# A change to a kernel

A Trainium2 kernel in Tile for eight cores. Each change is traced through the code before it is run; then its result is given, and at the end why.

## The inputs

From the reference program:

~~~python
D_MODEL = 1024
BATCH = 1
SEQ = 256
DEPTH = 2
CTX_LEN = 256
GRID_W = 64
N_MIXERS = 2
N_HEADS = 8
HEAD_DIM = 64
V_DIM = 2 * HEAD_DIM
QK_WIDTH = N_HEADS * 2 * HEAD_DIM
V_WIDTH = N_HEADS * V_DIM
ROPE_THETA = 10000.0
ROPE_PAIRS = HEAD_DIM // 4
N_FOURIER_GROUPS = 4
FOURIER_GROUP = D_MODEL // N_FOURIER_GROUPS
D_FF = 2816
N_MOD = 9
Q_BLOCK = 128
EPS = 1e-6
N_ATTN_LAYERS = (DEPTH + N_MIXERS - 1) // N_MIXERS
N_FOURIER_LAYERS = DEPTH // N_MIXERS
kernel_name = "hybrid_diffattn_fnet_macaron_dit_block"
_drawn_inputs = setup_float32
def setup_float32(seed: int = 0) -> dict:
    key = jax.random.key(0)
    ks = jax.random.split(key, 24)
    nrm = jax.random.normal
    f32 = jnp.float32
    NA, NF = N_ATTN_LAYERS, N_FOURIER_LAYERS
    return {
        "x": nrm(ks[0], (BATCH, SEQ, D_MODEL), f32),
        "c": nrm(ks[1], (BATCH, D_MODEL), f32),
        "ctx": nrm(ks[2], (BATCH, CTX_LEN, D_MODEL), f32),
        "c_ctx": nrm(ks[3], (D_MODEL,), f32),
        "norm_g": 1.0 + 0.05 * nrm(ks[4], (DEPTH, 3, D_MODEL), f32),
        "w_mod": 0.5 * nrm(ks[5], (DEPTH, D_MODEL, N_MOD * D_MODEL), f32) * D_MODEL ** -0.5,
        "b_mod": 0.01 * nrm(ks[6], (DEPTH, N_MOD * D_MODEL), f32),
        "ffn1_w_gu": nrm(ks[7], (DEPTH, D_MODEL, 2 * D_FF), f32) * D_MODEL ** -0.5,
        "ffn1_w_d": nrm(ks[8], (DEPTH, D_FF, D_MODEL), f32) * D_FF ** -0.5,
        "ffn2_w_gu": nrm(ks[9], (DEPTH, D_MODEL, 2 * D_FF), f32) * D_MODEL ** -0.5,
        "ffn2_w_d": nrm(ks[10], (DEPTH, D_FF, D_MODEL), f32) * D_FF ** -0.5,
        "attn_w_qkv": nrm(ks[11], (NA, D_MODEL, 2 * QK_WIDTH + V_WIDTH), f32) * D_MODEL ** -0.5,
        "attn_w_o": nrm(ks[12], (NA, V_WIDTH, D_MODEL), f32) * V_WIDTH ** -0.5,
        "attn_q_g": 1.0 + 0.05 * nrm(ks[13], (NA, HEAD_DIM), f32),
        "attn_k_g": 1.0 + 0.05 * nrm(ks[14], (NA, HEAD_DIM), f32),
        "attn_lam_q1": 0.1 * nrm(ks[15], (NA, HEAD_DIM), f32),
        "attn_lam_k1": 0.1 * nrm(ks[16], (NA, HEAD_DIM), f32),
        "attn_lam_q2": 0.1 * nrm(ks[17], (NA, HEAD_DIM), f32),
        "attn_lam_k2": 0.1 * nrm(ks[18], (NA, HEAD_DIM), f32),
        "attn_sub_g": 1.0 + 0.05 * nrm(ks[19], (NA, V_DIM), f32),
        "fourier_w": nrm(ks[20], (NF, D_MODEL, D_MODEL), f32) * D_MODEL ** -0.5,
    }
def setup_float32(seed=0):
    import zlib
    import numpy as np
    out = dict(_drawn_inputs(seed))
    spreads = {}
    factors = {'norm_g': 2.694,
     'b_mod': 3.318,
     'attn_q_g': 8.0,
     'attn_k_g': 8.0,
     'attn_lam_q1': 6.559,
     'attn_lam_k1': 8.0,
     'attn_lam_q2': 6.974,
     'attn_lam_k2': 8.0,
     'attn_sub_g': 4.837}
    for name, (base, spread) in spreads.items():
        noise = np.random.default_rng([zlib.crc32(name.encode()), seed]).standard_normal(out[name].shape)
        drawn = base * np.exp(spread * noise) if base else spread * noise
        out[name] = __import__('jax').numpy.asarray(drawn.astype(out[name].dtype))
    for name, factor in factors.items():
        out[name] = (out[name] * factor).astype(out[name].dtype)
    return out
def setup_inputs():
    return {k: jnp.asarray(v).astype(jnp.bfloat16) for k, v in setup_float32(0).items()}
~~~

## The kernel

This version passes the check below.

~~~python
import math
import numpy as np
import ml_dtypes
import concourse.bass as bass
from concourse import mybir
A8 = ("core_a", "core_b", "hbm")
ALU = mybir.AluOpType
AF = mybir.ActivationFunctionType
AX = mybir.AxisListType
F32, F16, BF, I32 = mybir.dt.float32, mybir.dt.float16, mybir.dt.bfloat16, mybir.dt.int32
GRP = [list(range(8))]
FF = 352
MT = ((0, 128), (128, 128), (256, 96))
def input_shard_spec():
    return {
        "c": (None, A8),
        "c_ctx": (A8,),
        "w_mod": (None, A8, None),
        "ffn1_w_d": (None, A8, None),
        "ffn2_w_d": (None, A8, None),
        "attn_w_o": (None, A8, None),
        "fourier_w": (None, None, A8),
    }
def _consts():
    n = np.arange(256)
    ang = 2 * np.pi * np.outer(n, n) / 256
    C = (np.cos(ang) / 16).reshape(2, 128, 256).transpose(1, 0, 2).reshape(128, 512)
    S = (np.sin(ang) / 16).reshape(2, 128, 256).transpose(1, 0, 2).reshape(128, 512)
    ident = np.eye(128)
    perm = np.zeros((128, 128))
    for p in range(128):
        perm[p ^ 16, p] = 1.0
    k16 = np.concatenate([ident, perm, C, S, -S], axis=1).astype(np.float16)
    blk = np.kron(np.eye(2), np.ones((64, 64))) / 64
    kbf = np.concatenate([ident, blk, np.full((128, 128), 1 / 1024), np.full((128, 128), 1 / 128)], axis=1)
    kbf = kbf.astype(ml_dtypes.bfloat16)
    rows = np.repeat(np.arange(4, dtype=np.float32), 64)
    cols = np.tile(np.arange(64, dtype=np.float32), 4)
    inv = (10000.0 ** (-(np.arange(16, dtype=np.float32) / 16))).astype(np.float32)
    a = np.concatenate([rows[:, None] * inv, cols[:, None] * inv], axis=-1).reshape(256, 2, 16)
    cos, sin = np.cos(a), np.sin(a)
    ct = np.zeros((128, 256), np.float32)
    st = np.zeros((128, 256), np.float32)
    for p in range(128):
        ax, hh, i = (p // 32) % 2, (p // 16) % 2, p % 16
        ct[p] = cos[:, ax, i]
        st[p] = sin[:, ax, i] * (-1.0 if hh == 0 else 1.0)
    kf = np.concatenate([ct, st], axis=1).astype(np.float32)
    return k16, kbf, kf
def kernel(tc, ins, outs):
    nc = tc.nc
    V, S, P, T, Y = nc.vector, nc.scalar, nc.gpsimd, nc.tensor, nc.sync
    ET = mybir.EngineType
    NOSYNC = mybir.DependencyInfo(mybir.DependencyClass.NoSync, mybir.DependencyReason.DATA)
    SYNC = mybir.DependencyInfo(mybir.DependencyClass.Sync, mybir.DependencyReason.DATA)
    c16, cbf, cf = _consts()
    d16, dbf, dfl = nc.inline_tensor(c16, name="k16"), nc.inline_tensor(cbf, name="kbf"), nc.inline_tensor(cf, name="kfl")
    pid = Y.partition_id()
    with tc.sbuf_pool(name="sb", bufs=1) as sb, tc.sbuf_pool(name="wk", bufs=2) as wk, tc.psum_pool(name="ps", bufs=1) as ps, tc.manual_schedule(engines={ET.PE, ET.Activation, ET.DVE, ET.SP, ET.Pool}):
        def bank(tag, bufs, dt=F32):
            return ps.tile([128, 512] if dt == F32 else [128, 1024], dt, tag=tag, bufs=bufs, name=tag)
        def gu_bank(dt=F32):
            return bank("gu", 3, dt)
        def dn_bank(dt=F32):
            return bank("dn", 3, dt)
        def sm_bank(dt=F32):
            return bank("sm", 2, dt)
        MW = {"m0": 32, "m1": 64, "m2": 24, "m3": 72}
        order = "m0 m1 p0 p1 h0 r0 p0 h1 r1 p1 m2 h0 r0 h1 r1 p0 p1 h0 h1 r0 m3 r1 p0 h0 r0 p1 h1 p0 r1 h0 r0 p1 h1 r1 f h0 h1 r0 r1 p0 o0 p1 o1".split()
        loads = []
        paced = [False]
        def ld(out, in_, after=None):
            i = Y.dma_start(out=out, in_=in_)
            if paced[0]:
                tc.add_manual_dep(i.ins, loads[-2].ins.name, SYNC, reason="pace")
            if after is not None:
                tc.add_manual_dep(i.ins, after.ins.name, SYNC, reason="pace")
            loads.append(i)
            return i
        craw = sb.tile([128, 2], BF, name="craw")
        wm0 = sb.tile([128, 9216], BF, tag="wm", name="wm0")
        k16 = sb.tile([128, 1792], F16, name="k16s")
        kbf = sb.tile([128, 512], BF, name="kbfs")
        kfl = sb.tile([128, 512], F32, name="kfls")
        id16, perm16 = k16[:, 0:128], k16[:, 128:256]
        idbf, blk64, on1024, on128 = kbf[:, 0:128], kbf[:, 128:256], kbf[:, 256:384], kbf[:, 384:512]
        xt = [wk.tile([128, 1024], BF, tag="rv", bufs=4, name=f"xt{g}") for g in range(4)]
        xo = sb.tile([64, 1024], BF, name="xo")
        bm = sb.tile([72, 2, 128], BF, name="bm")
        ng = sb.tile([48, 128], BF, name="ng")
        tok = [ins["ctx"][0][0:128, :], ins["ctx"][0][128:256, :], ins["x"][0][0:128, :], ins["x"][0][128:256, :]]
        wgu, wd = {}, {}
        def ld_gu(l, f, parts=1):
            w = sb.tile([128, 8, 2, FF], BF, name=f"wgu{l}{f}")
            wgu[l, f] = w
            n = 8 // parts
            out = []
            for j in range(2):
                src = ins[f"ffn{f}_w_gu"][l][:, bass.ds(pid * FF + j * 2816, FF)].rearrange("(k p) f -> p k f", p=128)
                for q in range(parts):
                    out.append(lambda o=w[:, q * n:(q + 1) * n, j, :], s=src[:, q * n:(q + 1) * n, :], **kw: ld(o, s, **kw))
            return out
        def ld_d(l, f):
            w = sb.tile([128, 3, 1024], BF, name=f"wd{l}{f}")
            ld(w[:, 0:2, :], ins[f"ffn{f}_w_d"][l][0:256, :].rearrange("(k p) f -> p k f", p=128))
            ld(w[0:96, 2, :], ins[f"ffn{f}_w_d"][l][256:352, :])
            wd[l, f] = w
        S.dma_start(out=craw[:, 0:1], in_=ins["c"][0].rearrange("(p o) -> p o", o=1))
        S.dma_start(out=craw[:, 1:2], in_=ins["c_ctx"].rearrange("(p o) -> p o", o=1))
        ld(xt[0][:], tok[0])
        ld(k16[:, 0:256], d16[:, 0:256])
        ld(wm0[:, 0:2048], ins["w_mod"][0][:, 0:2048])
        ld(kbf[:], dbf[:, :])
        ld(ng[:], ins["norm_g"].rearrange("l j (a p) -> (l j a) p", p=128))
        ld(bm[:], ins["b_mod"].rearrange("l (b p) -> b l p", p=128))
        ld(xt[1][:], tok[1])
        gu01 = ld_gu(0, 1, 2)
        gu01[0]()
        eps = sb.tile([128, 1], F32, name="eps")
        V.memset(eps[:], 1e-6)
        mhalf = sb.tile([128, 1], F32, name="mhalf")
        V.memset(mhalf[:], -0.5)
        ones1 = sb.tile([1, 128], F32, name="ones1")
        V.memset(ones1[:], 1.0)
        wz = sb.tile([128, 128], F16, name="wz")
        V.memset(wz[:], 0.0)
        def warm(n, tile):
            for _ in range(n):
                T.matmul(tile[:, 0:128], lhsT=wz[:], rhs=wz[:], start=True, stop=True)
        def rsqrt(out, v, w, name):
            t = wk.tile([128, w], F32, tag=f"rs_t{w}", name=name + "t")
            u = wk.tile([128, w], F32, tag=f"rs_u{w}", name=name + "u")
            V.tensor_scalar(out.bitcast(I32), v.bitcast(I32), -0.5, float(0x5F1FFFF9), ALU.mult, ALU.add)
            yield
            V.tensor_tensor(t[:], out, out, ALU.mult)
            yield
            V.scalar_tensor_tensor(u[:], t[:], -0.703952253, v, ALU.mult, ALU.mult)
            yield
            V.scalar_tensor_tensor(out, u[:], 0.703952253 * 2.38924456, out, ALU.add, ALU.mult)
            yield
            V.tensor_tensor(t[:], out, out, ALU.mult)
            yield
            V.scalar_tensor_tensor(u[:], t[:], -0.5, v, ALU.mult, ALU.mult)
            yield
            V.scalar_tensor_tensor(out, u[:], 1.5, out, ALU.add, ALU.mult)
        def run(*gens):
            gens = list(gens)
            while gens:
                for g in list(gens):
                    if next(g, StopIteration) is StopIteration:
                        gens.remove(g)
        def late(g, n):
            for _ in range(n):
                yield
            yield from g
        opened = []
        def out_tile(kind):
            c = kind[0]
            if c == "p":
                return wk.tile([128, 8, 128], F16, tag="rv", bufs=4, name="rv")
            if c == "h":
                return wk.tile([128, 8, 8, 16], F16, tag="hall", bufs=4, name="hall")
            if c == "r":
                return wk.tile([128, 8, 16], F32, tag="rb", bufs=4, name="rb")
            if c == "m":
                return sb.tile([128, 8, MW[kind]], F32, name="mr" + kind)
            if c == "f":
                return sb.tile([128, 8, 2, 16], F16, name="fr")
            return wk.tile([128, 1024], BF, tag="xr", name="oall")
        def view(kind, t):
            if kind[0] == "h":
                return t[:].rearrange("p r a t -> p r (a t)")
            if kind[0] == "f":
                return t[:].rearrange("p a h t -> p a (h t)")
            return t[:]
        def open_next():
            if not order or opened:
                return
            kind = order.pop(0)
            t = out_tile(kind)
            o = view(kind, t)
            cm = tc.collective(replica_groups=GRP, shared_outs=[o], sems=1, stream=kind)
            opened.append((kind, t, o, cm, cm.__enter__()))
        def exchange(kind, in_):
            open_next()
            k2, t, o, cm, cc = opened.pop()
            assert k2 == kind, (k2, kind)
            c = kind[0]
            pat = dict(rearrange="R p S f -> S p R f") if c in "pf" else dict(repeat="R p f -> S (R p) f" if c == "o" else "R p f -> S p R f")
            inc = cc.remote_dma_broadcast_einops(o, in_, remote_sem=cc.sems[0], **pat)
            cc.wait_inc(cc.sems[0], inc, acquire=[o])
            cm.__exit__(None, None, None)
            open_next()
            return t
        wms = [wm0]
        cs = sb.tile([128, 2], F16, name="cs")
        S.activation(cs[:], craw[:], AF.Silu)
        cop = {}
        def mods_partial(l, b0, b1, nv, name, stream):
            n = b1 - b0
            pm = sm_bank()
            for b in range(b0, b1):
                T.matmul(pm[:, (b - b0) * nv:(b - b0 + 1) * nv], lhsT=wms[l][:, b * 128:(b + 1) * 128], rhs=cs[:, 0:nv], start=True, stop=True)
            mine = sb.tile([128, n * nv], F32, name=name + "p")
            cop[name] = V.tensor_copy(mine[:], pm[:, 0:n * nv])
            return exchange(stream, mine[:])
        bt = sb.tile([128, 2, 72], F32, name="bt")
        gt = sb.tile([128, 2, 3, 8], F32, name="gt")
        md = {(0, 0): sb.tile([128, 9, 8], F32, name="md00"), (0, 1): sb.tile([128, 9, 8], F32, name="md01"), (1, 0): sb.tile([128, 9, 8], F32, name="md10")}
        md16 = {}
        coef = {}
        def mods_finish(l, every, b0, b1, nv):
            n = b1 - b0
            tot = sb.tile([128, n * nv], F32, name=f"mt{l}{b0}")
            V.tensor_reduce(tot[:], every[:].rearrange("p r f -> p f r"), AX.X, ALU.add)
            for v in reversed(range(nv)):
                V.tensor_tensor(md[l, v][:].rearrange("p k a -> p (k a)")[:, b0:b1], tot[:].rearrange("p (n v) -> p n v", v=nv)[:, :, v], bt[:, l, b0:b1], ALU.add)
        def mod_ab(l, v, j):
            a = sb.tile([128, 8], F32, name=f"ca{l}{v}{j}")
            V.scalar_tensor_tensor(a[:], md[l, v][:, 3 * j + 1, :], 1.0, gt[:, l, j, :], ALU.add, ALU.mult)
            coef[l, v, j] = (a, md[l, v][:, 3 * j, :])
        def mod_b16(l, j, vs):
            t = sb.tile([128, 8, len(vs)], F16, name=f"sh{l}{j}")
            for i, v in enumerate(vs):
                V.tensor_scalar(t[:, :, i], md[l, v][:, 3 * j, :], 16.0 if (l, j) == (1, 1) else 1.0, None, ALU.mult)
            md16[l, j] = t
        def mod_gate(l, v, j):
            if j == 1:
                coef[l, v, "g", j] = md[l, v][:, 5, :]
            else:
                g = sb.tile([128, 8], F32, name=f"cg{l}{v}{j}")
                V.tensor_scalar(g[:], md[l, v][:, 3 * j + 2, :], 8.0, None, ALU.mult)
                coef[l, v, "g", j] = g[:]
        ss = [sb.tile([128, 1], F32, name=f"ss{g}") for g in range(4)]
        r0 = [sb.tile([128, 1], F32, name=f"r0{g}") for g in range(4)]
        xT = {}
        def stat(g, eng):
            junk = wk.tile([128, 1024], F16, tag="junk", name="junk")
            if eng is S:
                S.activation(junk[:], xt[g][:], AF.Square, scale=1 / 32, accum_out=ss[g][:])
            else:
                V.scalar_tensor_tensor(junk[:], xt[g][:], 1 / 1024, xt[g][:], ALU.mult, ALU.mult, accum_out=ss[g][:])
            if g == 0:
                V.tensor_scalar(ss[g][:], ss[g][:], 1e-6, None, ALU.add)
                run(rsqrt(r0[g][:], ss[g][:], 1, "r0n"))
            else:
                P.tensor_scalar(ss[g][:], ss[g][:], 1e-6, None, ALU.add)
                P.tensor_tensor(r0[g][:], ss[g][:], mhalf[:], ALU.pow)
        def xnorm(g, split=False):
            xr = wk.tile([128, 1024], F16, tag="xr", name="xr")
            V.tensor_scalar(xr[:], xt[g][:], r0[g][:], None, ALU.mult)
            pxs = [dn_bank(F16), dn_bank(F16)] if split else [dn_bank(F16)] * 2
            for a in range(8):
                T.transpose(pxs[a // 4][:, a * 128:(a + 1) * 128], xr[:, a * 128:(a + 1) * 128], id16)
            xT[g] = pxs
        h0 = [wk.tile([128, 8, 8, 16], F16, tag="hall", bufs=4, name=f"h0{g}").rearrange("p r a t -> p (r a t)").rearrange("p (a q) -> p a q", a=8) for g in range(4)]
        def h0_evac(g, eng):
            a_, b_ = coef[0, 1 if g < 2 else 0, 0]
            for a in KO:
                src = xT[g][a // 4][:, a * 128:(a + 1) * 128]
                if eng is V or (eng is None and a < 4):
                    V.tensor_scalar(h0[g][:, a, :], src, a_[:, a:a + 1], b_[:, a:a + 1], ALU.mult, ALU.add)
                else:
                    S.activation(h0[g][:, a, :], src, AF.Identity, bias=b_[:, a:a + 1], scale=a_[:, a:a + 1])
        KO = (0, 4, 1, 5, 2, 6, 3, 7)
        wp = gu_bank()
        warm(30, wp)
        stat(0, V)
        m00 = mods_partial(0, 0, 16, 2, "m00", "m0")
        xnorm(0, True)
        pb = sm_bank(BF)
        T.transpose(pb[:, 144:192], ng[:], idbf[0:48, 0:48])
        for l in range(2):
            T.transpose(pb[:, l * 72:(l + 1) * 72], bm[:, l, :], idbf[0:72, 0:72])
        V.tensor_copy(gt[:].rearrange("p l j a -> p (l j a)"), pb[:, 144:192])
        V.tensor_copy(bt[:].rearrange("p l b -> p (l b)"), pb[:, 0:144])
        stat(1, S)
        gu01[1](after=cop["m00"])
        gu01[2]()
        gu01[3]()
        ld(xt[2][:], tok[2])
        ld(wm0[:, 2048:4096], ins["w_mod"][0][:, 2048:4096])
        ld(wm0[:, 4096:6144], ins["w_mod"][0][:, 4096:6144])
        ld(xt[3][:], tok[3])
        ld_d(0, 1)
        for g in range(4):
            ld(xo[g * 16:(g + 1) * 16, :], (ins["ctx"][0] if g < 2 else ins["x"][0])[bass.ds(pid * 16 + (g % 2) * 128, 16), :])
        wq = sb.tile([128, 8, 3, 128], BF, name="wq")
        def loads_2(after):
          for j in (1, 2, 0):
            ld(wq[:, :, j, :], ins["attn_w_qkv"][0][:, bass.ds(pid * 128 + j * 1024, 128)].rearrange("(k p) f -> p k f", p=128), after=after if j == 1 else None)
          for j_, nm in enumerate(("attn_q_g", "attn_k_g")):
            for hf in range(2):
                Y.dma_start(out=qkg[hf * 64:(hf + 1) * 64, j_:j_ + 1], in_=ins[nm][0].rearrange("(p o) -> p o", o=1))
          ld(kfl[:], dfl[:, :])
          ld(wm0[:, 6144:9216], ins["w_mod"][0][:, 6144:9216])
          Y.dma_start(out=sg[:], in_=ins["attn_sub_g"][0].rearrange("(p o) -> p o", o=1))
          for j_, nm in enumerate(("attn_lam_q1", "attn_lam_k1", "attn_lam_q2", "attn_lam_k2")):
            Y.dma_start(out=lamv[:, j_, :], in_=ins[nm][:, :])
          ld(wo[:], ins["attn_w_o"][0])
          paced[0] = True
        qkg = sb.tile([128, 2], BF, name="qkg")
        sg = sb.tile([128, 1], BF, name="sg")
        lamv = sb.tile([1, 4, 64], BF, name="lamv")
        wo = sb.tile([128, 1024], BF, name="wo")
        def late_loads(after):
            gu = ld_gu(0, 2, 2)
            gu[0](after=after)
            for i in gu[1:]:
                i()
            ld_d(0, 2)
            ld(k16[:, 256:1792], d16[:, 256:1792])
            ld(wf[:], ins["fourier_w"][0].rearrange("(g k p) f -> p g k f", g=4, p=128))
            wm1 = sb.tile([128, 9216], BF, tag="wm", name="wm1")
            wms.append(wm1)
            for j in range(6):
                ld(wm1[:, j * 1536:(j + 1) * 1536], ins["w_mod"][1][:, j * 1536:(j + 1) * 1536])
            for i in ld_gu(1, 1, 2):
                i()
            ld_d(1, 1)
            for i in ld_gu(1, 2, 2):
                i()
            ld_d(1, 2)
        wf = sb.tile([128, 4, 2, 128], BF, name="wf")
        warm(20, wp)
        mods_finish(0, m00, 0, 16, 2)
        mod_ab(0, 1, 0)
        h0_evac(0, None)
        xnorm(1)
        mod_ab(0, 0, 0)
        h0_evac(1, V)
        def gu_tile(act, mi, rhs, l, f, rb=None):
            m0, mw = MT[mi]
            pg = gu_bank()
            for j in range(2):
                for i, k in enumerate(KO):
                    T.matmul(pg[0:mw, j * 128:(j + 1) * 128], lhsT=wgu[l, f][:, k, j, m0:m0 + mw], rhs=rhs(k), start=(i == 0), stop=(i == 7))
            sl = wk.tile([128, 128], F32, tag="sl", bufs=3, name="sl")
            if rb is None:
                S.activation(sl[0:mw, :], pg[0:mw, 0:128], AF.Silu)
                V.scalar_tensor_tensor(act[0:mw, mi, :], pg[0:mw, 128:256], 0.0625, sl[0:mw, :], ALU.mult, ALU.mult)
            else:
                r, bg = rb
                gr = wk.tile([128, 2, 128], F32, tag="gr", bufs=3, name="gr")
                V.tensor_tensor(gr[0:mw, 0, :], pg[0:mw, 0:128], r[0:mw], ALU.mult)
                S.activation(sl[0:mw, :], gr[0:mw, 0, :], AF.Silu, bias=bg[0:mw, mi:mi + 1])
                V.scalar_tensor_tensor(gr[0:mw, 1, :], pg[0:mw, 128:256], 0.0625, r[0:mw], ALU.mult, ALU.mult)
                return lambda: V.scalar_tensor_tensor(act[0:mw, mi, :], gr[0:mw, 1, :], bg[0:mw, 3 + mi:4 + mi], sl[0:mw, :], ALU.add, ALU.mult)
        def ffn_gu(rhs, l, f, rb=None, between=()):
            act = wk.tile([128, 3, 128], F16, tag="act", bufs=3, name="act")
            between = list(between)
            pend = None
            for mi in range(3):
                p2 = gu_tile(act, mi, rhs, l, f, rb)
                if pend is not None:
                    pend()
                pend = p2
                if between:
                    b = between.pop(0)
                    if b is not None:
                        b()
            if pend is not None:
                pend()
            return act
        def ffn_bias(l, f, j):
            pm = sm_bank()
            for jj in range(2):
                for mi, (m0, mw) in enumerate(MT):
                    c = jj * 3 + mi
                    for k in range(8):
                        T.matmul(pm[0:mw, c:c + 1], lhsT=wgu[l, f][:, k, jj, m0:m0 + mw], rhs=md16[l, j][:, k, :], start=(k == 0), stop=(k == 7))
            t = sb.tile([128, 6], F32, name=f"gb{l}{f}")
            for c0, c1, mw in ((0, 2, 128), (2, 3, 96), (3, 5, 128), (5, 6, 96)):
                V.tensor_scalar(t[0:mw, c0:c1], pm[0:mw, c0:c1], 1.0 if c0 < 3 else 0.0625, None, ALU.mult)
            return t
        def down(act, w, kts, gate, stream, mid=None):
            part = wk.tile([128, 8, 8, 16], F16, tag="part", bufs=3, name="part")
            pds = [dn_bank(), dn_bank()]
            n = len(kts)
            early = [(h, i) for h in range(2) for i in range(n - 1)]
            for h, i in early + [(0, n - 1), (1, n - 1)]:
                mi, mw = kts[i]
                if i == n - 1 and h == 0 and mid is not None:
                    mid()
                for q in range(4):
                    T.matmul(pds[h][:, q * 128:(q + 1) * 128], lhsT=w(mi, mw, h * 4 + q), rhs=act(mi, mw), start=(i == 0 and q == 0), stop=(i == n - 1 and q == 3))
            for a in range(4):
                S.activation(part[:, :, a, :], pds[0][:, a * 128:(a + 1) * 128].rearrange("p (s t) -> p s t", s=8), AF.Identity, scale=gate[:, a:a + 1])
            V.tensor_tensor(part[:].rearrange("p s a t -> p a s t")[:, 4:8], pds[1][:].rearrange("p (a s t) -> p a s t", a=4, s=8), gate[:, 4:8, None, None].to_broadcast([128, 4, 8, 16]), ALU.mult)
            return exchange("p" + stream, part[:].rearrange("p s a t -> p s (a t)"))
        def ffn_down(act, l, f, gate, stream, mid=None):
            return down(lambda mi, mw: act[0:mw, mi, :], lambda mi, mw, a: wd[l, f][0:mw, mi, a * 128:(a + 1) * 128], [(i, m[1]) for i, m in enumerate(MT)], gate, stream, mid)
        def resid_sum(rv, xr):
            psu = sm_bank()
            for r in range(8):
                T.matmul(psu[:, 0:128], lhsT=id16, rhs=rv[:, r, :], start=(r == 0), stop=(r == 7))
            return V.tensor_tensor(xr[:].rearrange("p a t -> p (a t)"), xr[:].rearrange("p a t -> p (a t)"), psu[:, 0:128], ALU.add)
        def norm_send(xr, a_, stream):
            xa = wk.tile([128, 8, 16], F16, tag="xa", bufs=3, name="xa")
            V.tensor_tensor(xa[:], xr[:], a_[:, :, None].to_broadcast([128, 8, 16]), ALU.mult)
            sq = wk.tile([128, 8, 16], BF, tag="sq", bufs=3, name="sq")
            S.activation(sq[:], xr[:], AF.Square)
            h = exchange("h" + stream, xa[:].rearrange("p a t -> p (a t)"))
            return h, sq
        def norm_rms(sq, stream, out, lnexp):
            pm = sm_bank()
            for a in range(8):
                T.matmul(pm[:, 0:16], lhsT=on1024, rhs=sq[:, a, :], start=(a == 0), stop=(a == 7))
            rr = wk.tile([128, 16], F32, tag="rr", bufs=3, name="rr")
            if lnexp:
                S.activation(rr[:], pm[:, 0:16], AF.Ln, bias=eps[:])
                last["rr"] = S.activation(rr[:], rr[:], AF.Exp, scale=-0.5)
                rb = exchange("r" + stream, rr[:])
                out.append(rb[:].rearrange("p r t -> p (r t)"))
                return
            yield
            vv = wk.tile([128, 16], F32, tag="vv", bufs=3, name="vv")
            V.tensor_scalar(vv[:], pm[:, 0:16], 1e-6, None, ALU.add)
            yield from rsqrt(rr[:], vv[:], 16, "nr")
            rb = exchange("r" + stream, rr[:])
            out.append(rb[:].rearrange("p r t -> p (r t)"))
        st = ("0", "1")
        acts = [None] * 4
        hA, rA, sqs = [None] * 4, [None] * 4, [None] * 4
        def n1(g, j, l=0):
            v = 1 if g < 2 else 0
            resid_sum(rvs[g], xres[g])
            hA[g], sqs[g] = norm_send(xres[g], coef[l, v, j][0], st[g % 2])
        last = {}
        def n2g(g):
            o = []
            yield from norm_rms(sqs[g], st[g % 2], o, False)
            rA[g] = o[0]
        def n2(g, lnexp=False):
            o = []
            run(norm_rms(sqs[g], st[g % 2], o, lnexp))
            rA[g] = o[0]
        rvs = [None] * 4
        xres = []
        def own_rows():
            po = sm_bank(BF)
            for a in range(8):
                T.transpose(po[:, a * 64:(a + 1) * 64], xo[:, a * 128:(a + 1) * 128], idbf[0:64, 0:64])
            for g in range(4):
                t = sb.tile([128, 8, 16], F32, name=f"xres{g}")
                V.tensor_copy(t[:], po[:, 0:512].rearrange("p (a q) -> p a q", a=8)[:, :, g * 16:(g + 1) * 16])
                xres.append(t)
        mm = {}
        def m01_send():
            mm["01"] = mods_partial(0, 16, 48, 2, "m01", "m1")
        stat(2, S)
        acts[0] = ffn_gu(lambda k: h0[0][:, k, :], 0, 1)
        xnorm(2)
        acts[1] = ffn_gu(lambda k: h0[1][:, k, :], 0, 1, between=(lambda: (h0_evac(2, V), m01_send(), loads_2(cop["m01"])), lambda: stat(3, S), None))
        xnorm(3)
        acts[2] = ffn_gu(lambda k: h0[2][:, k, :], 0, 1, between=(lambda: h0_evac(3, S), None, own_rows))
        mods_finish(0, mm["01"], 16, 48, 2)
        for v in (1, 0):
            mod_gate(0, v, 0)
            mod_ab(0, v, 1)
        mod_gate(0, 0, 1)
        mod_b16(0, 1, (0, 1))
        rvs[0] = ffn_down(acts[0], 0, 1, coef[0, 1, "g", 0], st[0])
        acts[3] = ffn_gu(lambda k: h0[3][:, k, :], 0, 1)
        S.preload_act_table_set("natural_log_exp_and_others")
        rvs[1] = ffn_down(acts[1], 0, 1, coef[0, 1, "g", 0], st[1])
        n1(0, 1)
        gf = sb.tile([128, 2, 2], F32, name="gf")
        qkg16 = sb.tile([128, 2], F16, name="qkg16")
        V.tensor_copy(qkg16[:], qkg[:])
        pgx = sm_bank()
        T.matmul(pgx[:, 0:2], lhsT=id16, rhs=qkg16[:], start=True, stop=True)
        T.matmul(pgx[:, 2:4], lhsT=perm16, rhs=qkg16[:], start=True, stop=True)
        V.tensor_copy(gf[:].rearrange("p s j -> p (s j)"), pgx[:, 0:4])
        V.tensor_scalar(gf[:, :, 0], gf[:, :, 0], 0.125, None, ALU.mult)
        ctab = sb.tile([128, 2, 2, 256], F32, name="ctab")
        for s in range(2):
            for j in range(2):
                V.tensor_scalar(ctab[:, s, j, :], kfl[:, s * 256:(s + 1) * 256], gf[:, s, j:j + 1], None, ALU.mult)
        rvs[2] = ffn_down(acts[2], 0, 1, coef[0, 0, "g", 0], st[0], lambda: n2(0, True))
        n1(1, 1)
        rvs[3] = ffn_down(acts[3], 0, 1, coef[0, 0, "g", 0], st[1], lambda: n2(1, True))
        m02 = mods_partial(0, 48, 72, 1, "m02", "m2")
        gb = {}
        qb_ = sb.tile([128, 3, 2], F32, name="qkvb")
        pm = sm_bank()
        for j in range(3):
            for k in range(8):
                T.matmul(pm[:, j * 2:j * 2 + 2], lhsT=wq[:, k, j, :], rhs=md16[0, 1][:, k, :], start=(k == 0), stop=(k == 7))
        V.tensor_copy(qb_[:].rearrange("p j v -> p (j v)"), pm[:, 0:6])
        lp = sb.tile([1, 2, 64], F32, name="lp")
        V.tensor_tensor(lp[:], lamv[:, 0::2, :], lamv[:, 1::2, :], ALU.mult)
        ls = sb.tile([1, 2], F32, name="ls")
        V.tensor_reduce(ls[:], lp[:], AX.X, ALU.add)
        le = sb.tile([1, 2], F32, name="le")
        S.activation(le[:], ls[:], AF.Exp)
        nl = sb.tile([1, 1], F32, name="nl")
        V.scalar_tensor_tensor(nl[:], le[:, 1:2], -0.2, le[:, 0:1], ALU.add, ALU.subtract)
        sgs = sb.tile([128, 1], F32, name="sgs")
        V.tensor_scalar(sgs[:], sg[:], 0.8, None, ALU.mult)
        qk = sb.tile([128, 2, 256], F16, name="qk")
        kc = sb.tile([128, 256], F16, name="kc")
        vtok = sb.tile([128, 4, 128], F16, name="vtok")
        def proj(g):
            pk = dn_bank()
            js = (1, 2) if g < 2 else (0, 1, 2)
            for j in js:
                for k in range(8):
                    T.matmul(pk[:, j * 128:(j + 1) * 128], lhsT=wq[:, k, j, :], rhs=hA[g][:, :, k, :], start=(k == 0), stop=(k == 7))
            return pk
        def qkv(g, pk):
            v = 1 if g < 2 else 0
            n0 = 1 if g < 2 else 0
            nn = 2 - n0
            t0 = (g % 2) * 128
            W = nn * 128
            raw = wk.tile([128, 3, 128], F32, tag="raw", name="raw")
            V.tensor_tensor(raw[:, n0:3, :], pk[:, n0 * 128:384].rearrange("p (j t) -> p j t", t=128), rA[g][:, None, :].to_broadcast([128, 3 - n0, 128]), ALU.mult)
            yield
            r16 = wk.tile([128, 2, 128], F16, tag="r16", name="r16")
            sq = wk.tile([128, 2, 128], BF, tag="hsq", name="hsq")
            for j in range(n0, 2):
                S.activation(sq[:, j, :], raw[:, j, :], AF.Square, bias=qb_[:, j, v:v + 1])
            V.tensor_tensor(r16[:, n0:2, :], raw[:, n0:2, :], qb_[:, n0:2, v:v + 1].to_broadcast([128, nn, 128]), ALU.add)
            if g >= 2:
                psw = gu_bank()
                T.matmul(psw[:, 0:256], lhsT=perm16, rhs=r16[:].rearrange("p j t -> p (j t)"), start=True, stop=True)
            pm = sm_bank()
            T.matmul(pm[:, 0:W], lhsT=blk64, rhs=sq[:, n0:2, :].rearrange("p j t -> p (j t)"), start=True, stop=True)
            yield
            r = wk.tile([128, 2, 128], F32, tag="hr", name="hr")
            rf = r[:, n0:2, :].rearrange("p j t -> p (j t)")
            S.activation(rf, pm[:, 0:W], AF.Ln, bias=eps[:])
            S.activation(rf, rf, AF.Exp, scale=-0.5)
            if g >= 2:
                m1 = wk.tile([128, 2, 128], F32, tag="m1", name="m1")
                m2 = wk.tile([128, 2, 128], F32, tag="m2", name="m2")
                V.tensor_tensor(m1[:], r16[:], ctab[:, 0, :, t0:t0 + 128], ALU.mult)
                V.tensor_tensor(m2[:], psw[:, 0:256].rearrange("p (j t) -> p j t", j=2), ctab[:, 1, :, t0:t0 + 128], ALU.mult)
                V.tensor_tensor(m1[:], m1[:], m2[:], ALU.add)
                V.tensor_tensor(qk[:, :, t0:t0 + 128], m1[:], r[:], ALU.mult)
            else:
                V.scalar_tensor_tensor(kc[:, t0:t0 + 128], r16[:, 1, :], gf[:, 0, 1:2], r[:, 1, :], ALU.mult, ALU.mult)
            yield
            vT = wk.tile([128, 128], F16, tag="vT", name="vT")
            S.activation(vT[:], raw[:, 2, :], AF.Identity, bias=qb_[:, 2, v:v + 1])
            pv = sm_bank(F16)
            T.transpose(pv[:, 0:128], vT[:], id16)
            S.copy(vtok[:, g, :], pv[:, 0:128])
        n1(2, 1)
        pks = [proj(0)]
        n2(2, True)
        n1(3, 1)
        pks.append(proj(1))
        n2(3, True)
        late_loads(last["rr"])
        pks.append(proj(2))
        run(qkv(0, pks[0]), late(qkv(1, pks[1]), 1))
        pks.append(proj(3))
        run(qkv(2, pks[2]), late(qkv(3, pks[3]), 1))
        pnl = sm_bank()
        T.matmul(pnl[:, 0:1], lhsT=ones1[:], rhs=nl[:], start=True, stop=True)
        nlam = sb.tile([128, 1], F32, name="nlam")
        V.tensor_copy(nlam[:], pnl[:, 0:1])
        es, rz = {}, {}
        def scores(qb, c):
            pS = gu_bank()
            q_ = qk[c * 64:(c + 1) * 64, 0, qb * 128:(qb + 1) * 128]
            T.matmul(pS[:, 0:256], lhsT=q_, rhs=kc[c * 64:(c + 1) * 64, :], start=True, stop=True)
            T.matmul(pS[:, 256:512], lhsT=q_, rhs=qk[c * 64:(c + 1) * 64, 1, :], start=True, stop=True)
            nm = wk.tile([128, 1], F32, tag="nm", bufs=4, name="nm")
            V.tensor_reduce(nm[:], pS[:], AX.X, ALU.max, negate=True)
            yield
            e = wk.tile([128, 512], F16, tag="e", bufs=4, name="e")
            z = wk.tile([128, 1], F32, tag="z", bufs=4, name="z")
            S.activation(e[:], pS[:], AF.Exp, bias=nm[:], accum_out=z[:])
            yield
            r = wk.tile([128, 1], F32, tag="rz", bufs=4, name="rz")
            V.reciprocal(r[:], z[:])
            if c == 1:
                V.tensor_tensor(r[:], r[:], nlam[:], ALU.mult)
                V.tensor_scalar(e[:], e[:], r[:], None, ALU.mult)
            es[qb, c], rz[qb, c] = e, r
        on = {}
        def attend(qb):
            am = wk.tile([128, 512], F16, tag="am", name="am")
            V.scalar_tensor_tensor(am[:], es[qb, 0][:], rz[qb, 0][:], es[qb, 1][:], ALU.mult, ALU.add)
            yield
            pT = sm_bank(F16)
            for kb in range(4):
                T.transpose(pT[:, kb * 128:(kb + 1) * 128], am[:, kb * 128:(kb + 1) * 128], id16)
            aT = wk.tile([128, 512], F16, tag="aT", name="aT")
            if qb == 0:
                S.copy(aT[:], pT[:, 0:512])
            else:
                V.tensor_copy(aT[:], pT[:, 0:512])
            yield
            pO = dn_bank()
            for kb in range(4):
                T.matmul(pO[:, 0:128], lhsT=vtok[:, kb, :], rhs=aT[:, kb * 128:(kb + 1) * 128], start=(kb == 0), stop=(kb == 3))
            osq = wk.tile([128, 128], BF, tag="osq", name="osq")
            S.activation(osq[:], pO[:, 0:128], AF.Square)
            yield
            pm = sm_bank()
            T.matmul(pm[:, 0:128], lhsT=on128, rhs=osq[:], start=True, stop=True)
            ro = wk.tile([128, 128], F32, tag="ro", name="ro")
            S.activation(ro[:], pm[:, 0:128], AF.Ln, bias=eps[:])
            S.activation(ro[:], ro[:], AF.Exp, scale=-0.5)
            yield
            t = wk.tile([128, 128], F16, tag="on", name="on")
            V.scalar_tensor_tensor(t[:], pO[:, 0:128], sgs[:], ro[:], ALU.mult, ALU.mult)
            on[qb] = t
            rvs[2 + qb] = down(lambda mi, mw: on[qb][:], lambda mi, mw, a: wo[:, a * 128:(a + 1) * 128], [(0, 128)], coef[0, 0, "g", 1], st[qb])
        def both(a, b, c):
            run(a, b)
            yield
            yield from c
        run(scores(0, 0), late(scores(0, 1), 0), late(scores(1, 0), 1), late(scores(1, 1), 1))
        run(attend(0), attend(1))
        mods_finish(0, m02, 48, 72, 1)
        mod_ab(0, 0, 2)
        mod_gate(0, 0, 2)
        mod_b16(0, 2, (0,))
        gb[0, 2] = ffn_bias(0, 2, 2)
        S.preload_act_table(AF.Silu)
        def ffn_layer(l, f, gate, bias, nxt, pre=(None, None, None), post=(), mid=()):
            h2 = hA[2]
            a0 = ffn_gu(lambda k: h2[:, :, k, :], l, f, (rA[2], bias), between=pre[:3])
            g3 = n2g(3) if pre[0] is None and pre[2] is not None else None
            rvs[2] = ffn_down(a0, l, f, gate, st[0], (lambda: next(g3)) if g3 else None)
            if g3:
                run(g3)
            h3, r3 = hA[3], rA[3]
            if nxt is not None:
                bt_ = (None, lambda: n1(2, nxt[1], nxt[0]), lambda: n2(2))
            else:
                bt_ = (None, None, lambda: final(0))
            a1 = ffn_gu(lambda k: h3[:, :, k, :], l, f, (r3, bias), between=bt_)
            for m in post:
                m()
            rvs[3] = ffn_down(a1, l, f, gate, st[1])
            for m in mid:
                m()
        def final(i):
            resid_sum(rvs[2 + i], xres[2 + i])
            xb = wk.tile([128, 8, 16], BF, tag="xb", name="xb")
            V.tensor_copy(xb[:], xres[2 + i][:])
            pt = sm_bank(BF)
            for a in range(8):
                T.transpose(pt[0:16, a * 128:(a + 1) * 128], xb[:, a, :], idbf)
            ot = wk.tile([16, 1024], BF, tag="junk", name="ot")
            V.tensor_copy(ot[:], pt[0:16, :])
            oall = exchange("o" + st[i], ot[:])
            Y.dma_start(out=outs[0][0][i * 128:(i + 1) * 128, :], in_=oall[:])
        pq = sb.tile([128, 8, 2, 128], F16, name="pq")
        def fold(s):
            for mt in range(2):
                pp = dn_bank()
                for kt in range(2):
                    o = 256 + s * 512 + kt * 256 + mt * 128
                    T.matmul(pp[:].rearrange("p (g f) -> p g f", g=4), lhsT=k16[:, o:o + 128], rhs=wf[:, :, kt, :], start=(kt == 0), stop=(kt == 1))
                if mt == 0:
                    V.tensor_copy(pq[:, mt::2, s, :], pp[:].rearrange("p (g f) -> p g f", g=4))
                else:
                    S.copy(pq[:, mt::2, s, :], pp[:].rearrange("p (g f) -> p g f", g=4))
        fold(0)
        n1(2, 2)
        fold(1)
        n1(3, 2)
        n2(2)
        m1 = mods_partial(1, 0, 72, 1, "m1", "m3")
        def mods1_fin():
            mods_finish(1, m1, 0, 72, 1)
            for j in range(3):
                mod_ab(1, 0, j)
                mod_gate(1, 0, j)
                mod_b16(1, j, (0,))
        def bias(l, f, j):
            def go():
                gb[l, f] = ffn_bias(l, f, j)
            return go
        ffn_layer(0, 2, coef[0, 0, "g", 2], gb[0, 2], (1, 0), pre=(lambda: n2(3), None, mods1_fin), post=(bias(1, 1, 0),))
        ffn_layer(1, 1, coef[1, 0, "g", 0], gb[1, 1], (1, 1), pre=(None, None, lambda: n1(3, 0, 1)))
        pf = dn_bank()
        for i in range(2):
            g = 2 + i
            if i == 1:
                n1(3, 1, 1)
                g3 = n2g(3)
                run(g3)
            hc = wk.tile([128, 8, 128], F16, tag="hc", name="hc")
            hv = hA[g][:].rearrange("p r a t -> p a r t")
            V.tensor_copy(hc[:, 0:4, :].rearrange("p a (r t) -> p a r t", r=8), hv[:, 0:4])
            S.copy(hc[:, 4:8, :].rearrange("p a (r t) -> p a r t", r=8), hv[:, 4:8])
            ph = dn_bank()
            for n_, k in enumerate(KO):
                T.matmul(ph[:, 0:256], lhsT=hc[:, k, :], rhs=pq[:, k, :, :].rearrange("p s f -> p (s f)"), start=(n_ == 0), stop=(n_ == 7))
            prt = sm_bank()
            T.matmul(prt[:, 0:1], lhsT=rA[g][0:1, :], rhs=ones1[0:1, 0:1], start=True, stop=True)
            rt = wk.tile([128, 1], F32, tag="rt", name="rt")
            V.tensor_copy(rt[:], prt[:, 0:1])
            t = wk.tile([128, 256], F16, tag="hp", name="hp")
            V.tensor_scalar(t[:], ph[:, 0:256], rt[:], None, ALU.mult)
            for s in range(2):
                o = 256 + (0 if s == 0 else 1024) + i * 256
                T.matmul(pf[:, 0:256], lhsT=t[:, s * 128:(s + 1) * 128], rhs=k16[:, o:o + 256], start=(i == 0 and s == 0), stop=(i == 1 and s == 1))
            if i == 0:
                for k in range(8):
                    T.matmul(pf[:, 0:1], lhsT=pq[:, k, 0, :], rhs=md16[1, 1][:, k, :], start=False, stop=False)
        fo = sb.tile([128, 8, 2, 16], F16, name="fo")
        V.tensor_copy(fo[:].rearrange("p s h t -> p h s t"), pf[:, 0:256].rearrange("p (h s t) -> p h s t", h=2, s=8))
        fr = exchange("f", fo[:].rearrange("p s h t -> p s (h t)"))
        gb[1, 2] = ffn_bias(1, 2, 2)
        tmp = wk.tile([128, 8, 2, 16], F32, tag="ftmp", name="ftmp")
        V.tensor_tensor(tmp[:], fr[:], coef[1, 0, "g", 1][:, :, None, None].to_broadcast([128, 8, 2, 16]), ALU.mult)
        for i in range(2):
            g = 2 + i
            V.tensor_tensor(xres[g][:], xres[g][:], tmp[:, :, i, :], ALU.add)
            hA[g], sqs[g] = norm_send(xres[g], coef[1, 0, 2][0], st[i])
        n2(2)
        n2(3)
        ffn_layer(1, 2, coef[1, 0, "g", 2], gb[1, 2], None)
        final(1)
~~~

## The check

Each version is built for the chip and then run in the instruction-level simulator with its race detector on. The run must end, and the outputs must be finite and agree with the reference within bounds. A version can fail by a data race, a semaphore race, a deadlock, NaN or inf, wrong values, a read of memory that it has not written, or a refusal by the build. The simulator fills memory that was never written with NaN and refuses most reads of bytes that still belong to an earlier tile. Tile gives a tile its slot at its first write; tiles of one tag take their slots in the order in which the code first writes them, while other ready work may be reordered; a deadlock over slots is found when the kernel is built.

## Change 1, to the kernel above

~~~diff
--- before.py
+++ after.py
@@ -66,7 +66,7 @@
         def sm_bank(dt=F32):
             return bank("sm", 2, dt)
         MW = {"m0": 32, "m1": 64, "m2": 24, "m3": 72}
-        order = "m0 m1 p0 p1 h0 r0 p0 h1 r1 p1 m2 h0 r0 h1 r1 p0 p1 h0 h1 r0 m3 r1 p0 h0 r0 p1 h1 p0 r1 h0 r0 p1 h1 r1 f h0 h1 r0 r1 p0 o0 p1 o1".split()
+        order = "m0 m1 p0 p1 c0 p0 c1 p1 h0 r0 h1 r1 m2 p0 p1 h0 h1 r0 m3 r1 p0 h0 p1 r0 h1 p0 r1 h0 p1 r0 h1 r1 f h0 h1 r0 r1 p0 o0 p1 o1".split()
         loads = []
         paced = [False]
         def ld(out, in_, after=None):
@@ -120,6 +120,8 @@
         V.memset(eps[:], 1e-6)
         mhalf = sb.tile([128, 1], F32, name="mhalf")
         V.memset(mhalf[:], -0.5)
+        ones16 = sb.tile([16, 128], F32, name="ones16")
+        V.memset(ones16[:], 1.0)
         ones1 = sb.tile([1, 128], F32, name="ones1")
         V.memset(ones1[:], 1.0)
         wz = sb.tile([128, 128], F16, name="wz")
@@ -160,6 +162,8 @@
                 return wk.tile([128, 8, 128], F16, tag="rv", bufs=4, name="rv")
             if c == "h":
                 return wk.tile([128, 8, 8, 16], F16, tag="hall", bufs=4, name="hall")
+            if c == "c":
+                return wk.tile([128, 8, 80], F32, tag="hctx", name="hctx")
             if c == "r":
                 return wk.tile([128, 8, 16], F32, tag="rb", bufs=4, name="rb")
             if c == "m":
@@ -342,9 +346,9 @@
             else:
                 r, bg = rb
                 gr = wk.tile([128, 2, 128], F32, tag="gr", bufs=3, name="gr")
-                V.tensor_tensor(gr[0:mw, 0, :], pg[0:mw, 0:128], r[0:mw], ALU.mult)
+                V.tensor_tensor(gr[0:mw, 0, :].rearrange("p (r t) -> p r t", r=8), pg[0:mw, 0:128].rearrange("p (r t) -> p r t", r=8), r[0:mw], ALU.mult)
                 S.activation(sl[0:mw, :], gr[0:mw, 0, :], AF.Silu, bias=bg[0:mw, mi:mi + 1])
-                V.scalar_tensor_tensor(gr[0:mw, 1, :], pg[0:mw, 128:256], 0.0625, r[0:mw], ALU.mult, ALU.mult)
+                V.scalar_tensor_tensor(gr[0:mw, 1, :].rearrange("p (r t) -> p r t", r=8), pg[0:mw, 128:256].rearrange("p (r t) -> p r t", r=8), 0.0625, r[0:mw], ALU.mult, ALU.mult)
                 return lambda: V.scalar_tensor_tensor(act[0:mw, mi, :], gr[0:mw, 1, :], bg[0:mw, 3 + mi:4 + mi], sl[0:mw, :], ALU.add, ALU.mult)
         def ffn_gu(rhs, l, f, rb=None, between=()):
             act = wk.tile([128, 3, 128], F16, tag="act", bufs=3, name="act")
@@ -404,6 +408,22 @@
             return h, sq
         def norm_rms(sq, stream, out, lnexp):
             pm = sm_bank()
+            if not lnexp:
+                for a in range(8):
+                    T.matmul(pm[0:16, 0:1], lhsT=sq[:, a, :], rhs=on1024[:, 0:1], start=(a == 0), stop=(a == 7))
+                yield
+                v1 = wk.tile([16, 1], F32, tag="v1", name="v1")
+                V.tensor_scalar(v1[:], pm[0:16, 0:1], 1e-6, None, ALU.add)
+                P.tensor_tensor(v1[:], v1[:], mhalf[0:16, :], ALU.pow)
+                yield
+                dg = wk.tile([16, 16], F32, tag="dg", name="dg")
+                V.tensor_scalar(dg[:], id16[0:16, 0:16], v1[:], None, ALU.mult)
+                T.matmul(pm[:, 16:32], lhsT=ones16[:], rhs=dg[:], start=True, stop=True)
+                rr = wk.tile([128, 16], F32, tag="rr", bufs=3, name="rr")
+                V.tensor_copy(rr[:], pm[:, 16:32])
+                rb = exchange("r" + stream, rr[:])
+                out.append(rb)
+                return
             for a in range(8):
                 T.matmul(pm[:, 0:16], lhsT=on1024, rhs=sq[:, a, :], start=(a == 0), stop=(a == 7))
             rr = wk.tile([128, 16], F32, tag="rr", bufs=3, name="rr")
@@ -411,26 +431,37 @@
                 S.activation(rr[:], pm[:, 0:16], AF.Ln, bias=eps[:])
                 last["rr"] = S.activation(rr[:], rr[:], AF.Exp, scale=-0.5)
                 rb = exchange("r" + stream, rr[:])
-                out.append(rb[:].rearrange("p r t -> p (r t)"))
-                return
-            yield
-            vv = wk.tile([128, 16], F32, tag="vv", bufs=3, name="vv")
-            V.tensor_scalar(vv[:], pm[:, 0:16], 1e-6, None, ALU.add)
-            yield from rsqrt(rr[:], vv[:], 16, "nr")
-            rb = exchange("r" + stream, rr[:])
-            out.append(rb[:].rearrange("p r t -> p (r t)"))
+                out.append(rb)
         st = ("0", "1")
         acts = [None] * 4
         hA, rA, sqs = [None] * 4, [None] * 4, [None] * 4
         def n1(g, j, l=0):
             v = 1 if g < 2 else 0
             resid_sum(rvs[g], xres[g])
+            if v == 1:
+                a_ = coef[l, v, j][0]
+                xc = wk.tile([128, 80], F32, tag="xc", name="xc")
+                V.tensor_tensor(xc[:, 0:64].bitcast(F16).rearrange("p (a t) -> p a t", a=8), xres[g][:], a_[:, :, None].to_broadcast([128, 8, 16]), ALU.mult)
+                sq = wk.tile([128, 8, 16], BF, tag="sq", bufs=3, name="sq")
+                S.activation(sq[:], xres[g][:], AF.Square)
+                hA[g], sqs[g] = xc, sq
+                return
             hA[g], sqs[g] = norm_send(xres[g], coef[l, v, j][0], st[g % 2])
         last = {}
         def n2g(g):
             o = []
             yield from norm_rms(sqs[g], st[g % 2], o, False)
             rA[g] = o[0]
+        def n2c(g):
+            pm = sm_bank()
+            for a in range(8):
+                T.matmul(pm[:, 0:16], lhsT=on1024, rhs=sqs[g][:, a, :], start=(a == 0), stop=(a == 7))
+            rr = hA[g][:, 64:80]
+            S.activation(rr, pm[:, 0:16], AF.Ln, bias=eps[:])
+            S.activation(rr, rr, AF.Exp, scale=-0.5)
+            t = exchange("c" + st[g % 2], hA[g][:])
+            hA[g] = t[:, :, 0:64].bitcast(F16).rearrange("p r (a t) -> p r a t", a=8)
+            rA[g] = t[:, :, 64:80]
         def n2(g, lnexp=False):
             o = []
             run(norm_rms(sqs[g], st[g % 2], o, lnexp))
@@ -477,10 +508,9 @@
         for s in range(2):
             for j in range(2):
                 V.tensor_scalar(ctab[:, s, j, :], kfl[:, s * 256:(s + 1) * 256], gf[:, s, j:j + 1], None, ALU.mult)
-        rvs[2] = ffn_down(acts[2], 0, 1, coef[0, 0, "g", 0], st[0], lambda: n2(0, True))
+        rvs[2] = ffn_down(acts[2], 0, 1, coef[0, 0, "g", 0], st[0], lambda: n2c(0))
         n1(1, 1)
-        rvs[3] = ffn_down(acts[3], 0, 1, coef[0, 0, "g", 0], st[1], lambda: n2(1, True))
-        m02 = mods_partial(0, 48, 72, 1, "m02", "m2")
+        rvs[3] = ffn_down(acts[3], 0, 1, coef[0, 0, "g", 0], st[1], lambda: n2c(1))
         gb = {}
         qb_ = sb.tile([128, 3, 2], F32, name="qkvb")
         pm = sm_bank()
@@ -515,7 +545,7 @@
             t0 = (g % 2) * 128
             W = nn * 128
             raw = wk.tile([128, 3, 128], F32, tag="raw", name="raw")
-            V.tensor_tensor(raw[:, n0:3, :], pk[:, n0 * 128:384].rearrange("p (j t) -> p j t", t=128), rA[g][:, None, :].to_broadcast([128, 3 - n0, 128]), ALU.mult)
+            V.tensor_tensor(raw[:, n0:3, :].rearrange("p j (r t) -> p j r t", r=8), pk[:, n0 * 128:384].rearrange("p (j r t) -> p j r t", r=8, t=16), rA[g][:, None, :, :].to_broadcast([128, 3 - n0, 8, 16]), ALU.mult)
             yield
             r16 = wk.tile([128, 2, 128], F16, tag="r16", name="r16")
             sq = wk.tile([128, 2, 128], BF, tag="hsq", name="hsq")
@@ -553,6 +583,7 @@
         n1(3, 1)
         pks.append(proj(1))
         n2(3, True)
+        m02 = mods_partial(0, 48, 72, 1, "m02", "m2")
         late_loads(last["rr"])
         pks.append(proj(2))
         run(qkv(0, pks[0]), late(qkv(1, pks[1]), 1))
@@ -623,23 +654,25 @@
         mod_b16(0, 2, (0,))
         gb[0, 2] = ffn_bias(0, 2, 2)
         S.preload_act_table(AF.Silu)
-        def ffn_layer(l, f, gate, bias, nxt, pre=(None, None, None), post=(), mid=()):
+        def ffn_layer(l, f, gate, bias, nxt, pre=(None, None, None), g3=None, btw=None, post=()):
             h2 = hA[2]
-            a0 = ffn_gu(lambda k: h2[:, :, k, :], l, f, (rA[2], bias), between=pre[:3])
-            g3 = n2g(3) if pre[0] is None and pre[2] is not None else None
+            a0 = ffn_gu(lambda k: h2[:, :, k, :], l, f, (rA[2], bias), between=pre)
+            if g3 is not None:
+                g3 = n2g(3)
             rvs[2] = ffn_down(a0, l, f, gate, st[0], (lambda: next(g3)) if g3 else None)
             if g3:
                 run(g3)
             h3, r3 = hA[3], rA[3]
             if nxt is not None:
-                bt_ = (None, lambda: n1(2, nxt[1], nxt[0]), lambda: n2(2))
+                bt_ = (btw, lambda: n1(2, nxt[1], nxt[0]), None)
             else:
                 bt_ = (None, None, lambda: final(0))
             a1 = ffn_gu(lambda k: h3[:, :, k, :], l, f, (r3, bias), between=bt_)
+            g2 = n2g(2) if nxt is not None else None
+            rvs[3] = ffn_down(a1, l, f, gate, st[1], (lambda: (next(g2), next(g2))) if g2 else None)
+            if g2:
+                run(g2)
             for m in post:
-                m()
-            rvs[3] = ffn_down(a1, l, f, gate, st[1])
-            for m in mid:
                 m()
         def final(i):
             resid_sum(rvs[2 + i], xres[2 + i])
@@ -679,8 +712,8 @@
             def go():
                 gb[l, f] = ffn_bias(l, f, j)
             return go
-        ffn_layer(0, 2, coef[0, 0, "g", 2], gb[0, 2], (1, 0), pre=(lambda: n2(3), None, mods1_fin), post=(bias(1, 1, 0),))
-        ffn_layer(1, 1, coef[1, 0, "g", 0], gb[1, 1], (1, 1), pre=(None, None, lambda: n1(3, 0, 1)))
+        ffn_layer(0, 2, coef[0, 0, "g", 2], gb[0, 2], (1, 0), pre=(lambda: n2(3), None, None), btw=mods1_fin, post=(bias(1, 1, 0),))
+        ffn_layer(1, 1, coef[1, 0, "g", 0], gb[1, 1], (1, 1), pre=(None, None, lambda: n1(3, 0, 1)), g3=True)
         pf = dn_bank()
         for i in range(2):
             g = 2 + i
@@ -696,7 +729,7 @@
             for n_, k in enumerate(KO):
                 T.matmul(ph[:, 0:256], lhsT=hc[:, k, :], rhs=pq[:, k, :, :].rearrange("p s f -> p (s f)"), start=(n_ == 0), stop=(n_ == 7))
             prt = sm_bank()
-            T.matmul(prt[:, 0:1], lhsT=rA[g][0:1, :], rhs=ones1[0:1, 0:1], start=True, stop=True)
+            T.matmul(prt[:, 0:1], lhsT=rA[g][0:1].rearrange("p r t -> p (r t)"), rhs=ones1[0:1, 0:1], start=True, stop=True)
             rt = wk.tile([128, 1], F32, tag="rt", name="rt")
             V.tensor_copy(rt[:], prt[:, 0:1])
             t = wk.tile([128, 256], F16, tag="hp", name="hp")
~~~

### Trace

1. Hunks in order.
 - `order`: ctx `h`/`r` entries become `c0`, `c1`; `m2` and the tail move.
 - `ones16` [16,128] F32 is added.
 - `out_tile` gets kind `c`: tag `hctx`, [128,8,80] F32, 2 slots.
 - `gu_tile`: `r` becomes a [p,8,16] operand.
 - `norm_rms`, non-`lnexp`: new path with `v1`, `dg`, Pool `pow` and two uses of one `sm` bank; `rsqrt` at w=16 goes.
 - `n1` for ctx packs `xc`; `n2c` is new.
 - `m02` moves after `n2(3, True)`.
 - `qkv` uses a 4-D broadcast of `rA`.
 - `ffn_layer`: new arguments `g3` and `btw`; `n2(2)` becomes a generator split round the second `down`.
 - `prt` takes a rearranged `rA`.

2. Does the call order meet `assert k2 == kind`?
 - Start: m0, m1, p0, p1. `n1(0,1)` returns before any exchange. `mid` in `rvs[2]` gives c0, then p0; `rvs[3]` gives c1, p1.
 - Then `n1(2,1)` h0, `n2(2)` r0, h1, r1, m2. Attention gives p0, p1.
 - `n1(2,2)` h0, h1, r0, m3.
 - Layer (0,2): `n2(3)` r1, p0, `n1(2,0,1)` h0, p1, `run(g2)` r0.
 - Layer (1,1): `n1(3,0,1)` h1, p0, r1, `n1(2,1,1)` h0, p1, r0. The Fourier loop: h1, r1, f.
 - Last: h0, h1, r0, r1, p0, o0, p1, o1.
 - Every entry of the new string is consumed in turn.

3. Packing `xc`: `xc[:, 0:64].bitcast(F16)` is 64 words = 128 halves, viewed (8,16). `rr = hA[g][:, 64:80]` is the other 16 words, written by Ln then Exp. All 80 words are therefore written before `exchange("c"...)` reads them. The pattern is `R p f -> S p R f`, into [128,8,80]. The receiver takes `t[:, :, 0:64].bitcast(F16)` = [128,8,128], split to `p r a t`, and columns 64:80. Could F16 pairs look like an F32 NaN? That needs an all-ones 8-bit exponent, hence an F16 exponent of 31, which finite values lack. The size-changing bitcast keeps a contiguous last dim; no printed line refuses it.

4. `qkv` for ctx: `in1` is `rA[g][:, None, :, :]`, steps 0, 80, 1 over (2,8,16). That is three free dims. The existing `part` multiply in `down`, `"p s a t -> p a s t"` over (4,8,16), has the same rank on the same instruction. One input is PSUM (`pk`) and one SBUF, within the Trainium skill's limit of one PSUM tensor input for VectorE.

5. The new `norm_rms`: `lhsT=sq[:, a, :]` [128,16], `rhs=on1024[:, 0:1]`, out [16,1]: the sum over p and a of sq/1024, the mean per token. `v1` adds eps on Vector from PSUM; Pool raises it to -0.5 touching only SBUF, as GpSimd must. `dg` = identity × `v1`; `ones16.T @ dg` puts column t's value on all 128 partitions. K is 16 on both sides, both F32. Values are right.

6. Does the second `start=True` into `pm[:, 16:32]` harm column 0? By the Trainium skill a first matmul clears the bank's bits and not its data. Column 0's only reader is the `v1` add, and `dg` depends on `v1` through Pool, so the matmul also follows that read. No collision remains.

7. Could the held `pm` starve `sm` (2 slots)? In layer (0,2) `next(g2), next(g2)` takes it in `mid`; then come only `dn` matmuls, the gate ops and `exchange`, and `run(g2)` finishes with the copy to `rr`. No `sm_bank()` call falls between. `g3` in layer (1,1) is alike. At the double step PE issues only the mean matmuls; the matmul waiting on `dg` comes after the `down` matmuls. No cycle is seen.

8. Slots. `hall`: four `h0` tiles, then attention's two, so the seventh reuses the third; all readers of earlier users precede in program order. Opening of the ninth, after layer (0,2)'s p0, reuses attention's first `h`, finished by `proj(2)`. `rb` has two fewer users. `rv`: the `p` sequence is unchanged in count; the seventh takes `rvs[2]`, consumed by `n1(2,2)`'s earlier sibling `n1(2,1)`. That label needs correction in step 9. `hctx` and `xc` have two users for two slots.

9. Correction: the third `p0` is `rvs[2]` of the first FFN, consumed by `n1(2,1)`; the seventh `p` is layer (0,2)'s and reuses that slot. The conclusion stays.

10. Moved names. `mods1_fin` now runs as `btw` after tile 0 of the second `ffn_gu`; the following `n1(2,0,1)` reads `coef[1,0,0]`, made there. `bias(1,1,0)` runs in `post`, after `md16[1,0]`, and `gb[1,1]` is read at the next call. `rA[2]` for layer (1,1) comes from `run(g2)`, earlier. `r3` is bound after `run(g3)`. `m02` still precedes `late_loads`, so `wm1` over tag `wm` follows its reads, and `last["rr"]` comes from `n2(3, True)`.

11. Space, bytes per partition rounded to 32. `sb`: `wm` 18432, `wgu` 45056, `wd` 24576, constants and inputs (`k16s`, `kbfs`, `kfls`, `xo`, `bm`, `ng`, `craw`) 9504, eps to `wz` 1344, `m` tiles 6144, `fr`+`fo` 1024, modulation tiles 4032, `wq` 6144, `wo`+`wf` 4096, `ctab` 4096, `xres` 2048, `qk`+`kc`+`vtok` 2560, `pq` 4096, `lamv`+`lp` 1024, remaining small ones 416: 134592. `wk`: `rv`+`hall` 16384, `rb` 2048, `xr`+`junk` 8192, `hctx` 5120, `sl`+`gr`+`act`+`part` 13056, `xa`+`sq` 1536, `xc` 640, `v1`+`dg`+`rr`+`rt` 448, `rs_*1` 128, qkv tiles 11776, attention tiles 10624, `xb` 512, `hc`+`hp`+`ftmp` 7168: 77632. Together 212224 against about 212,800. It fits with about 600 bytes spare; builder-reserved constants do not show in the printed lines.

12. `gu_tile` rearranges both sides to (8,16), matching `r[0:mw]`; `rA[2]`, `rA[3]` are whole `rb` tiles there. `prt` flattens `rA[g][0:1]` to [1,128], K=1 with `ones1[0:1, 0:1]`. Both are consistent.

13. Weighing: no certain fault is found. The riskiest new access is the packed `xc`/`hctx` transfer, closed by its two writers covering columns 0:64 and 64:80; next is the thin SBUF margin, which the sum still allows. The forecast is a pass, with the build's space limit as the main doubt.

Verdict before the run: it passes the check (chance of passing: 77 in 100).

### Result

The version passed the check.

## Why change 1 passed

A near version produced NaN or inf:

~~~text
concourse.bass_interp.WorkerFailure: Worker process crashed during simulation: 7 (exit code 1)
Worker 7 raised bass_rust.NonfiniteError: xc_793 has 128 nan elements, 0.625%
~~~

From that version to this one:

~~~diff
--- before.py
+++ after.py
@@ -164,5 +164,5 @@
                 return wk.tile([128, 8, 8, 16], F16, tag="hall", bufs=4, name="hall")
             if c == "c":
-                return wk.tile([128, 8, 160], F16, tag="hctx", name="hctx")
+                return wk.tile([128, 8, 80], F32, tag="hctx", name="hctx")
             if c == "r":
                 return wk.tile([128, 8, 16], F32, tag="rb", bufs=4, name="rb")
@@ -441,6 +441,6 @@
             if v == 1:
                 a_ = coef[l, v, j][0]
-                xc = wk.tile([128, 160], F16, tag="xc", name="xc")
-                V.tensor_tensor(xc[:, 0:128].rearrange("p (a t) -> p a t", a=8), xres[g][:], a_[:, :, None].to_broadcast([128, 8, 16]), ALU.mult)
+                xc = wk.tile([128, 80], F32, tag="xc", name="xc")
+                V.tensor_tensor(xc[:, 0:64].bitcast(F16).rearrange("p (a t) -> p a t", a=8), xres[g][:], a_[:, :, None].to_broadcast([128, 8, 16]), ALU.mult)
                 sq = wk.tile([128, 8, 16], BF, tag="sq", bufs=3, name="sq")
                 S.activation(sq[:], xres[g][:], AF.Square)
@@ -457,10 +457,10 @@
             for a in range(8):
                 T.matmul(pm[:, 0:16], lhsT=on1024, rhs=sqs[g][:, a, :], start=(a == 0), stop=(a == 7))
-            rr = hA[g][:, 128:160].bitcast(F32)
+            rr = hA[g][:, 64:80]
             S.activation(rr, pm[:, 0:16], AF.Ln, bias=eps[:])
             S.activation(rr, rr, AF.Exp, scale=-0.5)
             t = exchange("c" + st[g % 2], hA[g][:])
-            hA[g] = t[:, :, 0:128].rearrange("p r (a t) -> p r a t", a=8)
-            rA[g] = t[:, :, 128:160].bitcast(F32)
+            hA[g] = t[:, :, 0:64].bitcast(F16).rearrange("p r (a t) -> p r a t", a=8)
+            rA[g] = t[:, :, 64:80]
         def n2(g, lnexp=False):
             o = []
~~~

The riskiest spot is the tile that mixes two dtypes: `xc` holds 128 F16 values and 16 F32 `rr` values per partition, and `exchange("c" + st[g % 2], hA[g][:])` sends all of it under one dtype.

The near version declared `wk.tile([128, 160], F16, ...)` and wrote `rr` through `hA[g][:, 128:160].bitcast(F32)`. The message, `xc_793 has 128 nan elements, 0.625%`, fits 128 of 128 × 160 = 20480 F16 elements, one per partition. `on1024` is constant, so its matmul gives every partition the same `rr`. The two versions differ only in declared dtype and views and do the same arithmetic into the same bytes, and the later one passes with finite outputs. The values are therefore not NaN themselves: a 16-bit half of an F32 value in `rr` reads as an F16 NaN, exponent 31 with a nonzero fraction.

`xc = wk.tile([128, 80], F32, ...)` prevents this. `rr = hA[g][:, 64:80]` is now checked as the F32 it is. The F16 pairs in words 0:64 can look like an F32 NaN or inf only if eight exponent bits are ones, which needs an F16 exponent of 31 in the upper half; finite F16 values never have it. The deciding rule is the simulator's: elements are judged in the dtype of the view through which an instruction or a DMA reads them, which for the send of `hA[g][:]`, with no bitcast, is the tile's declared dtype. That the same bits would be harmless on a chip was not run.

The trace in hindsight. The forecast was right. Step 3 decided it: it asked whether packed F16 pairs could look like an F32 NaN and closed that on the F16 exponent of 31. It did not consider the reverse packing, which the near version shows failing. Step 9 is false at "the third `p0` is `rvs[2]` of the first FFN": that is the second `p0`, the third `p`; the third `p0` belongs to attention. The slot conclusion holds: the seventh `p` follows the third in a four-slot tag. Step 11 recounts to 134592 + 77632 = 212224, about 600 under about 212,800. It left builder-reserved space open and step 3 left the size-changing bitcast open; the pass settles both for the build and the simulator.

To carry over. When a change packs two dtypes into one tile for a single transfer, check whether either kind's bits can read as NaN or inf in the dtype of the view that the transfer reads: finite F16 pairs read as F32 cannot, while halves of F32 values read as F16 can.
